# Two-layer modulated block with attention, convolution and Fourier branches, sigmoid gated

A Trainium2 kernel in Tile, and a series of changes to it. Each change is traced through the code, then its result is given.

The host code builds a list of jobs, and `run` walks it, loading weight tiles, splitting them into high and low F32R parts and then tracing each job's body. Most matrix products use three matmuls per block (high·high, low·high, high·low) that accumulate in PSUM; the Scalar engine makes the high parts and the Vector or GpSimd engine the low parts. The gate products of `pair` use seven block products in place of eight, with token sums made by `sums` and `last_sum` and weight sums made by `Sum` steps. Large buffers share the tags "A" to "F" and are taken over by later stages, while `tmp`, `row`, `aux` and `mm` tiles rotate through pools. The framework derives every semaphore from tile accesses; `tc.issue_after` and `pe` only add ordering.

## The inputs

The reference program's inputs, by name, type and shape:

~~~text
x_prompt: float32 [1, 128, 1024]
x_sample: float32 [1, 512, 1024]
cache_k: float32 [1, 2, 128, 2, 64]
cache_v: float32 [1, 2, 128, 2, 64]
c: float32 [1, 1024]
c_ctx: float32 [1024]
w_mod: float32 [2, 1024, 3072]
b_mod: float32 [2, 3072]
w_in: float32 [2, 1024, 7424]
sink: float32 [2, 8]
conv_w: float32 [2, 3, 512]
w_branch: float32 [2, 3, 512, 1024]
w_o: float32 [2, 1024, 1024]
ln_g: float32 [2, 1024]
ln_b: float32 [2, 1024]
~~~

## The kernel

This version passes the check below. Parts that the changes do not touch are left out, as marked.

~~~python
from contextlib import ExitStack
import numpy as np
import concourse.bacc as bacc
import concourse.bass as bass
import concourse.tile as tile
from concourse import mybir
from concourse.bass_utils import run_bass_kernel_spmd
from concourse.masks import make_identity
F32 = mybir.dt.float32
F32R = mybir.dt.float32r
AF = mybir.ActivationFunctionType
ALU = mybir.AluOpType
PSUM = bass.MemoryType.PSUM
DRAM = bass.MemoryType.DRAM
L = 2
D = 1024
NT = 5
TOK = 640
NK = 8
CH = 58
NEG = -1e30
N_RAW = 6
N_HL = 5
EPS = 1e-6
ALPHA = (2 * L) ** 0.25
C_Q, C_K, C_V, C_ZA, C_CB, C_CC, C_CX, C_ZB, C_FX, C_ZC, C_G = 0, 4, 5, 6, 10, 14, 18, 22, 26, 30, 34
KEYBLK = (0, 1, 3, 4, 5)
WINDOW = ((0, 3), (0, 4), (1, 5), (2, 5))
MASKPOS = (3, 1, 1, 0)
POOL_UNITS = ("w1_4_0", "w1_4_1")
def body(nc, tc, I, O, ctx):
    def pool(name, bufs, **kw):
        return ctx.enter_context(tc.tile_pool(name=name, bufs=bufs, **kw))
# ... lines 34 to 43 left out
    def tmp(name, dt=F32):
        return tp.tile([128, 1024], dt, name=name, tag="tmp")
    def row(name, dt=F32):
        return tq.tile([128, 643], dt, name=name, tag="row")
    def mmt(name):
        return pm.tile([128, 1024], F32, name=name, tag="mm")
    def aux(name):
        return pa.tile([128, 512], F32, name=name, tag="aux")
    def small(name, w=4):
        return sp.tile([128, w], F32, name=name, tag=f"s{w}")
    def fr(ap):
        return ap.bitcast(F32)
    def copy(out, in_):
        nc.scalar.activation(out, in_, AF.Copy)
    def sub(out, a, b):
        nc.vector.tensor_tensor(out=out, in0=a, in1=b, op=ALU.subtract)
    def mul(out, a, b):
        nc.vector.tensor_tensor(out=out, in0=a, in1=b, op=ALU.mult)
    def add(out, a, b):
        nc.vector.tensor_tensor(out=out, in0=a, in1=b, op=ALU.add)
    def split(h, l, x):
        copy(h, x)
        sub(l, x, fr(h))
    x_in = I["x"]
    condT = cst.tile([128, NK, 2], F32, name="condT")
    nc.scalar.dma_start(out=condT, in_=I["cond"])
    bmod = cst.tile([128, L, 24], F32, name="bmod")
    nc.scalar.dma_start(out=bmod, in_=I["b_mod"])
    pick = cst.tile([128, 2], F32, name="pick")
    nc.scalar.dma_start(out=pick, in_=I["pick"])
    ident = cst.tile([128, 128], F32, name="ident")
    make_identity(nc, ident)
    convw = cst.tile([128, L, 4, 3], F32, name="convw")
    sink = cst.tile([128, L, 8], F32, name="sink")
    nhalf = cst.tile([128, 1], F32, name="nhalf")
    nc.vector.memset(nhalf, -0.5)
    fold = cst.tile([128, 128], F32, name="fold")
    scond = cst.tile([128, NK, 2], F32, name="scond")
    nc.scalar.activation(scond, condT, AF.Sigmoid)
    mul(scond, scond, condT)
    scond32 = cst.tile([128, NK, 32], F32, name="scond32")
    nc.vector.memset(scond32, 0.0)
    nc.vector.tensor_copy(out=scond32[:, :, 0:2], in_=scond)
    modT = cst.tile([128, L, 24, 2], F32, name="modT")
    mask = cst.tile([128, 768], mybir.dt.bfloat16, name="mask")
    trig = cst.tile([128, 2, 3, 128], F32R, name="trig")
    def late_constants():
        nc.gpsimd.dma_start(out=fold, in_=I["fold"])
        nc.gpsimd.dma_start(out=sink, in_=I["sink"].partition_broadcast(128))
        nc.gpsimd.dma_start(out=convw, in_=I["conv_w"])
        nc.gpsimd.dma_start(out=mask, in_=I["mask"])
        nc.gpsimd.dma_start(out=trig, in_=I["trig"])
    act = big.tile([128, NT, 2, NK, 128], F32R, name="act", tag="act")
    xs = dp.tile([NT, 128, D], F32, name="xs")
    def shift(l, j, s):
        return modT[:, l, 2 * j, s:s + 1]
    def scale(l, j, s):
        return modT[:, l, 2 * j + 1, s:s + 1]
    class Raw:
        def __init__(self, src, nm):
            self.src, self.nm, self.tile = src, nm, None
            self.stage = build_stage[0]
        def load(self):
            self.tile = wr.tile([128, 512], F32, name=f"raw{self.nm}", tag="raw")
            if self.src is not None:
                nc.sync.dma_start(out=self.tile, in_=self.src)
    class Split:
        def __init__(self, raw, nm, frees):
            self.raws, self.nm, self.frees = [raw], nm, frees
        def emit(self, eng):
            raw = self.raws[0].tile
            self.hl = wp.tile([128, 2, 512], F32R, name=f"hl{self.nm}", tag="hl")
            copy(self.hl[:, 0], raw)
            eng.tensor_tensor(out=self.hl[:, 1], in0=raw, in1=fr(self.hl[:, 0]), op=ALU.subtract)
    class Sum:
        def __init__(self, out, a, b, frees=()):
            self.raws, self.frees = [out, a, b], frees
        def emit(self, eng):
            out, a, b = self.raws
            sub(out.tile, a.tile, b.tile)
# ... lines 124 to 127 left out
        def raw(self, i):
            return self.raws[i].tile
        def w(self, z, k):
            return self.units[k // 4].hl[:, z, (k % 4) * 128:(k % 4 + 1) * 128]
    def load(src, n, nm, plain=False):
        raws = [Raw(src[:, i * 512:(i + 1) * 512], f"{nm}_{i}") for i in range(n)]
        if plain:
            return Load(raws, frees=raws)
        return Load(raws, [Split(r, r.nm, [r]) for r in raws])
    jobs = []
    stage, build_stage = [0], [0]
    def next_stage():
        build_stage[0] += 1
    def open_stage():
        stage[0] += 1
    def job(body, load=None):
        jobs.append((load, body))
    def run():
        raws = [r for ld, _ in jobs if ld for r in ld.raws]
        steps = [x for ld, _ in jobs if ld for x in ld.steps]
        loaded = done = split = raw_live = hl_live = 0
        for i, (ld, bd) in enumerate(jobs):
            while i >= 3:
                if loaded < len(raws) and raws[loaded].stage <= stage[0] and raw_live < N_RAW:
                    raws[loaded].load()
                    loaded += 1
# ... lines 154 to 157 left out
                x = steps[done]
                if any(r.tile is None for r in x.raws):
                    break
                if isinstance(x, Sum):
                    x.emit(nc.vector)
                elif hl_live < N_HL:
                    behind = () if split == 4 or split > 7 else ("xT",) if split < 4 else ("hi", "lo")
                    with ExitStack() as st:
                        for name in behind:
                            st.enter_context(tc.issue_after(last[name].ins))
                        x.emit(nc.gpsimd if x.nm in POOL_UNITS else nc.vector)
                    split += 1
                    hl_live += 1
                else:
                    break
                raw_live -= len(x.frees)
                done += 1
            if ld:
                assert all(hasattr(u, "hl") for u in ld.units) and all(r.tile is not None for r in ld.raws), i
                bd(ld)
                hl_live -= len(ld.units)
# ... lines 179 to 181 left out
    def mod_scale(l, n):
        if n < 4:
            d = modT[:, l, n * 4 + 1:(n + 1) * 4:2, :]
            nc.vector.tensor_scalar(out=d, in0=d, scalar1=1.0, scalar2=None, op0=ALU.add)
    mod_acc = {}
    def mod_add(acc, k, w):
        for c in range(2):
            if k == 0:
                nc.vector.tensor_scalar(out=acc[:, c], in0=w, scalar1=scond[:, k, c:c + 1],
                                        scalar2=None, op0=ALU.mult)
            else:
                nc.vector.scalar_tensor_tensor(out=acc[:, c], in0=w, scalar=scond[:, k, c:c + 1],
                                               in1=acc[:, c], op0=ALU.mult, op1=ALU.add)
    def mod_sum(l, n, acc):
        flip = tmp(f"modf{l}{n}")
        nc.vector.transpose(out=flip, in_=acc.rearrange("p s n -> p (s n)"))
        part = sp.tile([128, 2, 4, 4], F32, name=f"modg{l}{n}", tag="s32")
# ... lines 199 to 208 left out
        mod_scale(l, n)
    def mod_steps(groups, acc, raws):
        todo = [(l, n, k) for l, n in groups for k in range(NK)]
        def fetch(i):
            if i < len(todo):
                l, n, k = todo[i]
                nc.sync.dma_start(out=raws()[i % len(raws())],
                                  in_=I["w_mod"][l * 6 + n - 4, k // 2, :, (k % 2) * 512:(k % 2 + 1) * 512])
        def step(i):
            def body():
                l, n, k = todo[i]
                if i == 0:
                    for j in range(len(raws()) - 1):
                        fetch(j)
                fetch(i + len(raws()) - 1)
                mod_add(acc(), k, raws()[i % len(raws())])
                if k == NK - 1:
                    mod_sum(l, n, acc())
            return body
        return [step(i) for i in range(len(todo))]
# ... lines 229 to 234 left out
        def body():
            l, n, kp = p
            if kp == 0:
                mod_acc[l, n] = tmp(f"moda{l}{n}").rearrange("p (s n) -> p s n", s=2)
            if p not in mod_raw:
                mod_load(p)
            if ahead:
                mod_load(ahead)
            for i in range(2):
                mod_add(mod_acc[l, n], 2 * kp + i, mod_raw[p][:, i * 512:(i + 1) * 512])
            if kp == 3:
                mod_sum(l, n, mod_acc[l, n])
        return body
    last = {}
    def moments(nm, x=None, st=None):
        if st is None:
            st = sp.tile([128, 2, 6], F32, name=f"st{nm}", tag="s12")
# ... lines 252 to 259 left out
    def norm(x, out, nm, on_act=False):
        mu, rs = moments(nm, x)
        if on_act:
            off = small(f"of{nm}", 1)
            nc.vector.tensor_scalar(out=off, in0=mu, scalar1=rs, scalar2=-1.0, op0=ALU.mult, op1=ALU.mult)
            nc.scalar.activation(out, x, AF.Identity, scale=rs, bias=off)
            return
        nc.vector.tensor_scalar(out=out, in0=x, scalar1=mu, scalar2=rs, op0=ALU.subtract, op1=ALU.mult)
    def pe(ins):
        tc.keep_in_program_order(ins)
    def transposed(xn, nm, pin=False):
        halves = []
        for i in range(2):
            ps = aux(f"tr{nm}{i}")
            for j in range(4):
                a = (4 * i + j) * 128
                tr = nc.tensor.transpose(ps[:, j * 128:(j + 1) * 128], xn[:, a:a + 128], ident)
                if pin:
                    pe(tr)
            halves.append(ps)
        return halves
    def make_h(l, t, xn, pin=False):
# ... lines 282 to 284 left out
        for j in range(NK):
# ... lines 286 to 291 left out
            if j % 4 == 3:
                hi, lo = act[:, t, 0, j - 3:j + 1], act[:, t, 1, j - 3:j + 1]
                w = v[:, (j - 3) * 128:(j + 1) * 128].rearrange("p (k c) -> p k c", c=128)
                last["h"] = nc.scalar.activation(hi, w, AF.Copy)
                if t == 3 or t < 4 and j == 7:
                    nc.gpsimd.tensor_tensor(out=lo, in0=w, in1=fr(hi), op=ALU.subtract)
                else:
                    sub(lo, w, fr(hi))
    GROUPS = ((0, 2, 256, 512), (2, 5, 512, 896))
    GROUPS3 = ((0, 2, 256, 512), (2, 4, 512, 768), (4, 5, 768, 896))
    first = {}
    def load_mod(j):
        if j % 2 == 0:
            tag = "ADEF"[j // 2]
            first["w"] = big.tile([128, 5120 if tag in "AD" else 4096], F32, name=f"rawm0{j}", tag=tag)
        first[j] = first["w"][:, j % 2 * 2048:(j % 2 + 1) * 2048]
        for i in range(2):
            nc.sync.dma_start(out=first[j][:, i * 1024:(i + 1) * 1024], in_=I["w_mod0"][2 * j + i])
    def start():
        first["x"] = big.tile([128, NT, D], F32, name="x0", tag="B")
        for t in range(NT):
            nc.sync.dma_start(out=first["x"][:, t], in_=x_in[t])
        for j in range(3):
            load_mod(j)
    ON_ACT = (1, 3)
    def start_norm():
        xT = first["xT"] = big.tile([128, NK, TOK], F32, name="xT0", tag="C")
        for t in range(NT):
            xn = tmp(f"xn0{t}")
            norm(first["x"][:, t], xn, f"h0{t}", t in ON_ACT)
            for i, ps in enumerate(transposed(xn, f"0{t}")):
                last["xT"] = nc.scalar.activation(xT[:, 4 * i:4 * i + 4, t * 128:(t + 1) * 128], ps.rearrange("p (k c) -> p k c", c=128), AF.Copy)
    early = {}
    def part(l, c, k, group, half=None):
        ps, ld = early[l, c]
        t0, t1, a, b = group
        mh, ml = act[:, t0:t1, 0, k], act[:, t0:t1, 1, k]
        for i, (z, m) in enumerate(((0, mh), (1, mh), (0, ml))):
            if half in (None, i // 2):
                pe(nc.tensor.matmul(ps[:, a:b], lhsT=ld.w(z, k), rhs=m, start=k == i == 0,
                                    stop=k == NK - 1 and i == 2))
    def begin_kv(l):
        for c in (C_K, C_V):
            early[l, c][0] = mmt(f"p{l}_{c}")
    def step(k, both=(C_K, C_V)):
        if k == 0:
            begin_kv(0)
        for c in both:
            for g in GROUPS:
                part(0, c, k, g)
    def between(S):
        begin_kv(1)
        def tokens(c, g):
            for k in range(NK):
                part(1, c, k, GROUPS3[g])
        tokens(C_K, 0)
        tokens(C_V, 0)
        tokens(C_K, 1)
        with tc.issue_after(last["h"].ins):
            make_h(1, 4, S["xn", 4], True)
        tokens(C_V, 1)
        for z in range(2):
            for k in range(NK):
                part(1, C_K, k, GROUPS3[2], z)
        tokens(C_V, 2)
    def mod_rows(j):
        pr = aux(f"modp{j}")
        for k in range(NK):
            c = 32 * (k % 4)
            pe(nc.tensor.matmul(pr[c:c + 32, 0:256], lhsT=scond32[:, k], rhs=first[j][:, k * 256:(k + 1) * 256],
                                start=k < 4, stop=k >= 4, tile_position=(0, c)))
        first["r", j] = row(f"modr{j}")[:, 0:256]
        copy(first["r", j], pr[:, 0:256])
    def mod_columns(j):
        rows = first["r", j]
        ps = aux(f"modq{j}")
        for i in range(2):
            pe(nc.tensor.matmul(ps[:, 2 * i:2 * i + 2], lhsT=rows[:, i * 128:(i + 1) * 128], rhs=pick,
                                start=True, stop=True))
        add(modT[:, 0, 2 * j], ps[:, 0:2], bmod[:, 0, 2 * j:2 * j + 1].broadcast_to([128, 2]))
        nc.vector.scalar_tensor_tensor(out=modT[:, 0, 2 * j + 1], in0=ps[:, 2:4], scalar=1.0,
                                       in1=bmod[:, 0, 2 * j + 1:2 * j + 2].broadcast_to([128, 2]),
                                       op0=ALU.add, op1=ALU.add)
        start_h(j)
    def start_rest():
        for i in range(3, NK):
            load_mod(i)
        for i in range(NK + 2):
            if i < NK:
                mod_rows(i)
            if 0 < i <= NK:
                mod_columns(i - 1)
            if i > 1:
                step(i - 2)
    def start_h(j):
        xT = first["xT"]
        for s, a, b in ((0, 0, 512), (1, 512, 640)):
            v = xT[:, j, a:b]
            nc.vector.tensor_scalar(out=v, in0=v, scalar1=scale(0, j, s), scalar2=shift(0, j, s),
                                    op0=ALU.mult, op1=ALU.add)
        x = xT[:, j].rearrange("p (t q) -> p t q", q=128)
        last["hi"] = nc.scalar.activation(act[:, :, 0, j], x, AF.Copy)
        last["lo"] = nc.vector.tensor_tensor(out=act[:, :, 1, j], in0=x, in1=fr(act[:, :, 0, j]), op=ALU.subtract)
    def product(ps, ld, nk, moving):
        for k in range(nk):
# ... lines 397 to 402 left out
    def inproj(l, c, use):
        ld = load(I["w_in"][l, c], 2, f"w{l}_{c}")
        def body(ld):
            if c in (C_K, C_V):
                use(early[l, c][0][:, 256:896])
                return
            use(product(mmt(f"p{l}_{c}"), ld, NK, lambda k, i, t0, t1: act[:, t0:t1, i, k]))
        if c in (C_K, C_V):
            early[l, c] = [None, ld]
        job(body, ld)
    def branch(l, b, c, y, use):
        def body(ld):
            use(product(mmt(f"pb{l}_{b}_{c}"), ld, 4, lambda k, i, t0, t1: y()[:, k, i, t0 * 128:t1 * 128]))
        job(body, load(I["w_branch"][l, b, c], 1, f"b{l}_{b}_{c}"))
# ... lines 417 to 421 left out
    def layer(l):
        S = {}
# ... lines 424 to 431 left out
        def begin():
            S["Q"] = big.tile([128, 8, TOK], F32R, name=f"Q{l}", tag="A")
            KV = big.tile([128, 5120], F32R, name=f"KV{l}", tag="B")
            S["KS"] = KV[:, 0:3072].rearrange("p (v s k) -> p v s k", v=2, s=2)
            S["VS"] = KV[:, 3072:4608].rearrange("p (b v s d) -> p b v s d", b=6, v=2, s=2)
            ropet = big.tile([128, 5120], F32, name=f"rope{l}", tag="D")
# ... lines 438 to 443 left out
            szt = big.tile([128, 4096], F32, name=f"sz{l}", tag="F")
            S["sz"] = szt[:, :4 * TOK].rearrange("p (c t) -> p c t", c=4)
            S["ya"] = big.tile([128, 4, 2, TOK], F32R, name=f"ya{l}", tag="C")
            P = big.tile([128, 5120], F32, name=f"P{l}", tag="E")
# ... lines 448 to 452 left out
            def body():
                if l:
                    with tc.issue_after(last["h"].ins if hasattr(last["h"], "ins") else last["h"]):
                        f()
                else:
                    f()
# ... lines 459 to 493 left out
        def use_q(c):
            def use(ps):
                Q = S["Q"]
# ... lines 497 to 509 left out
        def scores(u):
            def body():
                t, kv = u // 2, u % 2
                nm = f"{l}{t}{kv}"
                Q, KS, P = S["Q"], S["KS"], S["P"][:, u % 2]
                tok = slice(t * 128, (t + 1) * 128)
                b0, b1 = WINDOW[t] if t < 4 else (5, 6)
                W = (b1 - b0) * 128
# ... lines 518 to 557 left out
        def values(u):
            def body():
                t, kv = u // 2, u % 2
                nm = f"{l}{t}{kv}"
                VS, P = S["VS"], S["P"][:, u % 2]
# ... lines 563 to 587 left out
        def filler(c, use):
            fill.append((c, use))
# ... lines 590 to 597 left out
        def conv(j):
            def use_cc(ps):
                if j == 0:
                    S["yb"] = big.tile([128, 4, 2, TOK], F32R, name=f"yb{l}", tag="D")
# ... lines 602 to 635 left out
        side = mod_steps(((0, 4), (0, 5), (1, 0)) if l == 0 else (), lambda: S["moda"], lambda: S["modr"])
        def beside(n):
            for _ in range(n):
                if side:
                    job(side.pop(0))
# ... lines 641 to 655 left out
        def begin_fourier():
            S["dft"] = big.tile([128, 2, 3, 514], F32R, name=f"dft{l}", tag="E")
            nc.gpsimd.dma_start(out=S["dft"], in_=I["dft"])
            S["yc"] = big.tile([128, 4, 2, TOK], F32R, name=f"yc{l}", tag="A")
        job(begin_fourier)
        def use_fx(g):
            def use(ps):
                nm = f"{l}{g}"
                x = row(f"fx{nm}")
                copy(x[:, :TOK], ps)
                f = row(f"ff{nm}")
                add(f[:, 1:256], x[:, 1:256], x[:, 511:256:-1])
                sub(f[:, 257:512], x[:, 1:256], x[:, 511:256:-1])
                nc.gpsimd.tensor_copy(out=f[:, 0:512:256], in_=x[:, 0:512:256])
                nc.gpsimd.tensor_copy(out=f[:, 512:640], in_=x[:, 512:640])
                fh = row(f"fh{nm}", F32R)
                fl = row(f"fl{nm}", F32R)
                split(fh[:, :TOK], fl[:, :TOK], f[:, :TOK])
                S["f", g] = fh, fl
            return use
        def channels(g):
            def body():
                nm = f"{l}{g}"
                fh, fl = S["f", g]
                p1, p2, p3 = (aux(f"f{i}{nm}") for i in (1, 2, 3))
                for blk, out, c in ((0, p1[:, 0:256], 0), (1, p1[:, 256:512], 0), (2, p2[:, 0:256], None),
                                    (3, p2[:, 256:512], 1), (4, p3[:, 0:256], None)):
                    a = slice(blk * 128, blk * 128 + 128)
                    if c is None:
                        th, tl = (trig[:, z, 0:2].rearrange("p c k -> p (c k)") for z in range(2))
                        nc.tensor.matmul(out, lhsT=fh[:, a], rhs=th, start=True, stop=False)
                        nc.tensor.matmul(out, lhsT=fh[:, a], rhs=tl, start=False, stop=False)
                        nc.tensor.matmul(out, lhsT=fl[:, a], rhs=th, start=False, stop=True)
                    else:
                        nc.tensor.matmul(out, lhsT=fh[:, a], rhs=trig[:, :, c], start=True, stop=False)
                        nc.tensor.matmul(out[:, 0:128], lhsT=fl[:, a], rhs=trig[:, 0, c], start=False, stop=True)
                ah = tmp(f"ah{nm}", F32R)
                al = tmp(f"al{nm}", F32R)
                def two(t, a):
                    return t[:, a:a + 256].rearrange("p (b k) -> p b k", k=128)
                pv = p1.rearrange("p (b z k) -> p z b k", b=2, z=2)
                split(two(ah, 0), two(al, 0), pv[:, 0])
                split(ah[:, 256:640], al[:, 256:640], p2[:, 0:384])
                split(ah[:, 640:896], al[:, 640:896], p3[:, 0:256])
                add(two(al, 0), fr(two(al, 0)), pv[:, 1])
                add(al[:, 512:640], fr(al[:, 512:640]), p2[:, 384:512])
                S["a", g] = ah, al
            return body
        def positions(g):
            def body():
# ... lines 706 to 723 left out
                for a, c in ((640, 0), (768, 2)):
                    s = slice(a, a + 128)
                    nc.tensor.matmul(o2[:, 256:512], lhsT=ah[:, s], rhs=trig[:, :, c], start=c == 0, stop=False)
                    nc.tensor.matmul(pr, lhsT=al[:, s], rhs=trig[:, 0, c], start=False, stop=c == 2)
                sc = S["sc"]
                y = row(f"fy{nm}")
                copy(y[:, 0:257], ev[:, 0:257])
                copy(y[:, 511:256:-1], ev[:, 1:256])
                nc.scalar.activation(y[:, 512:640], o2[:, 384:512], AF.Copy, scale=2.0)
                add(y[:, 0:256], od, y[:, 0:256])
                sub(y[:, 511:256:-1], y[:, 511:256:-1], od[:, 1:256])
                nc.vector.scalar_tensor_tensor(out=y[:, 512:640], in0=pr, scalar=2.0, in1=y[:, 512:640],
                                               op0=ALU.mult, op1=ALU.add)
                nc.vector.scalar_tensor_tensor(out=sc[:, :TOK], in0=y[:, :TOK], scalar=1.0 / 256, in1=sc[:, :TOK],
                                               op0=ALU.mult, op1=ALU.mult)
                split(S["yc"][:, g, 0], S["yc"][:, g, 1], sc[:, :TOK])
            return body
        def use_zc(g):
            def use(ps):
                S["sc"] = silu(ps, f"zc{l}{g}")
            return use
        def begin_sums():
            tb = big.tile([128, 2, 2, 4, 320], F32R, name=f"tb{l}", tag="B")
            S["T"] = [tb[:, 0], tb[:, 1], big.tile([128, 4096], F32R, name=f"tf{l}", tag="F")[:, :2560].rearrange(
                "p (z k n) -> p z k n", z=2, k=4)]
        def block(kh, q, half, z):
            return act[:, :, z, 4 * kh + 2 * q:4 * kh + 2 * q + 2, 64 * half:64 * half + 64]
        def as_block(t):
            return t[:, :TOK].rearrange("p (k t i) -> p t k i", k=2, i=64)
        def whole(out, kh, q, half):
            add(as_block(out), fr(block(kh, q, half, 0)), fr(block(kh, q, half, 1)))
        def sums(q):
            def body():
                def put(i, t):
                    hi, lo = (S["T"][i][:, z, 2 * q:2 * q + 2].rearrange("p k n -> p (k n)") for z in range(2))
                    split(hi, lo, t[:, :TOK])
                a, b, c = row(f"ta{l}{q}"), row(f"tb{l}{q}"), tmp(f"tc{l}{q}")
                whole(a, 0, q, 1)
                whole(b, 0, q, 0)
                whole(c, 1, q, 1)
                sub(b[:, :TOK], a[:, :TOK], b[:, :TOK])
                add(a[:, :TOK], c[:, :TOK], a[:, :TOK])
                add(c[:, :TOK], c[:, :TOK], b[:, :TOK])
                put(1, c)
                put(0, b)
                put(2, a)
            return body
        def last_sum():
            for q in range(2):
                a, b = row(f"td{l}{q}"), row(f"te{l}{q}")
                whole(a, 1, q, 0)
                hi, lo = (S["T"][1][:, z, 2 * q:2 * q + 2].rearrange("p k n -> p (k n)") for z in range(2))
                add(b[:, :TOK], fr(hi), fr(lo))
                sub(a[:, :TOK], a[:, :TOK], b[:, :TOK])
                split(block(0, q, 1, 0), block(0, q, 1, 1), as_block(a))
        def quarter(t, half):
            return t.rearrange("p (t h i) -> p t h i", h=2, i=64)[:, :, half]
        def pair(b, m, between=()):
# ... lines 782 to 786 left out
            def old(half, kh):
                return lambda k, z: act[:, :, z, 4 * kh + k, 64 * half:64 * half + 64]
            def new(i):
                return lambda k, z: S["T"][i][:, z, k]
            def seventh(bank, moving, first, then):
                def body(ld):
                    if first:
                        ps[bank] = aux(f"{bank}{nm}")
                    out = ps[bank][:, :320]
                    for k in range(4):
                        for i, (z, y) in enumerate(((0, 0), (0, 1), (1, 0))):
                            nc.tensor.matmul(out, lhsT=ld.w(z, k), rhs=moving(k, y), start=first and k == i == 0,
                                             stop=k == 3 and i == 2, skip_group_check=True)
                    then(out.rearrange("p (t i) -> p t i", i=64))
                return body
            def keep(i, half):
                def then(out):
                    if not G:
                        if b == 0:
                            if m == 0:
                                S["ga"] = big.tile([128, NK, TOK], F32, name=f"ga{l}", tag="A")
                            G.extend(S["ga"][:, 2 * m + j] for j in range(2))
                        else:
                            G.extend(row(f"gs{nm}{j}")[:, :TOK] for j in range(2))
                        for j in range(2):
                            S["g", b, 2 * m + j] = G[j]
                    copy(quarter(G[i], half), out)
                return then
            def plus(i, half):
                return lambda out: add(quarter(G[i], half), out, quarter(G[i], half))
            def sigmoid(o, i):
                nc.scalar.activation(o, i, AF.Sigmoid)
            def last_y(out):
                sigmoid(quarter(G[1], 0), out)
                sigmoid(quarter(G[1], 1), quarter(G[1], 1))
            def last_z(out):
                plus(0, 1)(out)
                sigmoid(G[0], G[0])
            def u3(out):
                keep(1, 1)(out)
                plus(1, 1)(ps["z"][:, :320].rearrange("p (t i) -> p t i", i=64))
            def hl(raw, frees, i):
                return Split(raw, f"g{nm}p{i}", frees)
            job(seventh("y", old(0, 0), True, keep(0, 0)), Load([a11, a21, a22, s3, a12], [hl(a11, [], 1)]))
            job(seventh("x", old(0, 1), True, plus(0, 0)), Load([], [hl(a12, [], 2)]))
            job(seventh("y", new(1), False, keep(0, 1)),
                Load([], [Sum(s3, a21, a11), Sum(a21, a21, a22), Sum(a11, a11, a21), hl(a11, [], 6)]))
            job(seventh("z", new(0), True, lambda out: None), Load([], [hl(a21, [a21], 5)]))
            job(seventh("y", new(2), False, u3), Load([], [hl(s3, [s3], 7)]))
            if between:
                between[0]()
            job(seventh("y", lambda k, z: act[:, :, z, k, 64:128], False, last_y), Load([], [hl(a22, [a22], 4)]))
            job(seventh("z", old(1, 1), False, last_z), Load([], [Sum(a12, a12, a11, [a11]), hl(a12, [a12], 3)]))
            if between:
                between[1]()
        def use_p(b, c):
            def use(ps):
                if b == 1 and c == 0:
                    S["mg"] = big.tile([128, NK, TOK], F32, name=f"mg{l}", tag="E")
# ... lines 846 to 849 left out
                mul(sg, ps, sg)
                add(mg, mg, sg)
                if b == 0:
                    split(act[:, :, 0, c], act[:, :, 1, c], mg.rearrange("p (t q) -> p t q", q=128))
            return use
        wo = S["wo"] = {}
        def load_wo(i, tg, q):
            def body(ld):
                if q == 0:
                    flat = tg == "F"
                    w = big.tile([128, 2, 4, 512] if flat else [128, 5120], F32R, name=f"wo{l}{i}", tag=tg)
                    wo[i] = w if flat else w[:, :4096].rearrange("p (s k n) -> p s k n", s=2, k=4)
                w = wo[i]
                for z in range(2):
                    split(w[:, 0, 2 * q + z], w[:, 1, 2 * q + z], ld.raw(z))
            job(body, load(I["w_o"][l, i // 2, (i % 2) * 2 + q], 2, f"o{l}{i}{q}", True))
        fm = {}
        def begin_mod():
            t = big.tile([128, 4096], F32, name="modf", tag="F")
            fm["a"] = t[:, :1024].rearrange("p (s n) -> p s n", s=2)
            fm["r"] = [t[:, 1024 + 512 * i:1536 + 512 * i] for i in range(6)]
        if l == 0:
            side.extend(mod_steps(((1, 1),), lambda: fm["a"], lambda: fm["r"]))
            job(begin_mod)
        inproj(l, C_FX, use_fx(0))
        beside(2)
        inproj(l, C_FX + 1, use_fx(1))
        beside(2)
        for g in range(4):
            job(channels(g))
            beside(1)
            inproj(l, C_ZC + g, use_zc(g))
            if g == 3:
                job(last_sum)
            beside(1)
            job(positions(g))
            if g < 2:
                inproj(l, C_FX + g + 2, use_fx(g + 2))
            if g == 1:
                beside(99)
                job(begin_sums)
                job(sums(0))
            if g == 2:
                job(sums(1))
        pieces = [(1, n, kp) for n in ((2, 3) if l == 0 else (4, 5)) for kp in range(4)]
        def piece():
            if pieces:
                p = pieces.pop(0)
                job(mod_piece(p, pieces[0] if pieces else None))
        before = None
        for b, y in ((1, "yb"), (2, "yc"), (0, "ya")):
            for m in range(4):
                def product_of(i, b_m=before):
                    b, m, y = b_m
                    branch(l, b, 2 * m + i, lambda: S[y], use_p(b, 2 * m + i))
                pair(b, m, [lambda i=i, f=product_of: f(i) for i in range(2)] if before else ())
                before = (b, m, y) if b else None
                piece()
                if b == 2 and 1 <= m < 3:
                    load_wo(0, "D", m - 1)
        for c in range(NK):
            branch(l, 0, c, lambda: S["ya"], use_p(0, c))
            if c < 4:
                load_wo(*((1, "B", 0), (1, "B", 1), (2, "F", 0), (2, "F", 1))[c])
        load_wo(3, "A", 0)
        load_wo(3, "A", 1)
        def load_x(t):
            nc.sync.dma_start(out=S["xr"][:, t], in_=(x_in if l == 0 else xs)[t])
        def begin_out():
            S["xr"] = big.tile([128, NT, 1024], F32, name=f"xr{l}", tag="E")
            rowt = big.tile([128, 5120], F32, name=f"rows{l}", tag="C")
            rows = S["rows"] = rowt[:, :4096].rearrange("p (r n) -> p r n", r=4)
            def gates(s):
                nc.sync.dma_start(out=rows[:, s], in_=S["gates"][s].partition_broadcast(128))
# ... lines 924 to 929 left out
        def gate_rows():
# ... lines 931 to 934 left out
            S["gates"] = dp.tile([2, D], F32, name=f"gates{l}")
# ... lines 936 to 939 left out
        def is_last(t):
            return l == L - 1 and t == NT - 1
# ... lines 942 to 945 left out
            def body():
                for a, b in halves(t, n):
                    ps = aux(f"o{l}{t}{a}")[:, :b - a]
                    for k in range(NK):
                        w = wo[n * 2 + k // 4][:, :, k % 4, a - n * 512:b - n * 512]
                        nc.tensor.matmul(ps, lhsT=act[:, t, 0, k], rhs=w[:, 0], start=k == 0, stop=False)
                        nc.tensor.matmul(ps, lhsT=act[:, t, 0, k], rhs=w[:, 1], start=False, stop=False)
                        nc.tensor.matmul(ps, lhsT=act[:, t, 1, k], rhs=w[:, 0], start=False, stop=k == NK - 1)
                    out_ps[t, a] = ps
            return body
        def residual(t, n):
            def body():
                width = 256 if is_last(t) else 512
                if n == 0:
                    st = small(f"sto{l}{t}", 32)[:, 0:24] if is_last(t) else small(f"sto{l}{t}", 12)
                    S["st", t] = st.rearrange("p (g s) -> p g s", s=6)
                o = tmp(f"oy{l}{t}{n}")
                for a, b in halves(t, n):
                    x = S["xr"][:, t, a:b]
                    mul(o[:, :b - a], out_ps[t, a], S["rows"][:, 0 if t < 4 else 1, a:b])
                    nc.vector.scalar_tensor_tensor(out=x, in0=x, scalar=ALPHA, in1=o[:, :b - a],
                                                   op0=ALU.mult, op1=ALU.add)
                    for c in range(a, b, width):
                        nc.vector.bn_stats(out=S["st", t][:, c // width], in_=S["xr"][:, t, c:c + width])
            return body
        def finish(t):
            def body():
                rows, r = S["rows"], S["xr"][:, t]
                mu, rs = moments(f"o{l}{t}", st=S["st", t])
                parts = (slice(0, 512), slice(512, 1024)) if is_last(t) else (slice(0, 1024),)
                for c in parts:
                    nc.vector.scalar_tensor_tensor(out=r[:, c], in0=r[:, c], scalar=mu, in1=rows[:, 2, c],
                                                   op0=ALU.subtract, op1=ALU.mult)
                for i, c in enumerate(parts):
                    nc.vector.scalar_tensor_tensor(out=r[:, c], in0=r[:, c], scalar=rs, in1=rows[:, 3, c],
                                                   op0=ALU.mult, op1=ALU.add)
                    if l:
                        (nc.scalar if i else nc.sync).dma_start(out=(O["y_sample"][t] if t < 4 else O["y_prompt"])[:, c],
                                                                in_=r[:, c])
                if l == 0:
                    nc.sync.dma_start(out=xs[t], in_=r)
                    S["xn", t] = tmp(f"xn1{t}")
                    norm(r, S["xn", t], f"h1{t}", t < 4)
# ... lines 989 to 996 left out
        for t in range(NT):
# ... lines 998 to 1001 left out
            if t < NT - 2:
                job(lambda t=t: load_x(t + 2))
            if 0 < t < NT - 1:
                job(oproj(t + 1, 0))
                next_h(t - 1)
            if t == NT - 1 and l == 0:
                next_h(t - 1, True)
            job(finish(t))
            if t == 1:
                job(open_stage)
        if l == 0:
            job(lambda: between(S))
        next_stage()
    job(start)
    job(start_norm)
    job(lambda: None)
    job(start_rest)
    def gated_constants():
        with tc.issue_after(last["lo"].ins):
            late_constants()
    job(gated_constants)
    for l in range(L):
        layer(l)
    run()
def constants():
    f = np.float32
    r = np.arange(128)
    tri_p = np.where(r[None, :] >= r[:, None], 0.0, NEG)
    tri_n = np.where(r[None, :] <= r[:, None], 0.0, NEG)
    z = np.zeros((128, 128))
    mask = np.concatenate([z, tri_p, z, z, tri_n, z], axis=1).astype(f)
    tok = np.arange(512)
    inv = (f(10000.0) ** (-np.arange(16, dtype=f) / f(16))).astype(f)
    rope = np.zeros((128, 2, 512), f)
    for p in range(128):
        d = p % 64
        pos = (tok // 64 if d < 32 else tok % 64).astype(f)
        ang = (pos * inv[d % 16]).astype(f).astype(np.float64)
        rope[p, 0] = np.cos(ang)
        rope[p, 1] = np.sin(ang) * (-1.0 if d % 32 < 16 else 1.0)
    def parts(a):
# ... lines 1043 to 1045 left out
        m, e = np.frexp(a - h)
        lo = np.ldexp(np.rint(m * 4096.0) / 4096.0, e)
        return h.astype(f), lo.astype(f)
    a = 2 * np.pi * ((r[:, None] * r[None, :]) % 128) / 128
    th, tl = parts(np.stack([np.cos(a), np.sin(a), -np.sin(a)], axis=1))
    trig = np.stack([th, tl], axis=1)
    s, k = np.arange(256), np.arange(258)
    b = 2 * np.pi * ((s[:, None] * k[None, :]) % 512) / 512
    big = np.concatenate([np.cos(b), -np.sin(b[:, :256])], axis=1).reshape(2, 128, 514).transpose(1, 0, 2)
    alt = np.zeros((128, 1, 514))
    alt[0, 0, :258] = np.where(k % 2 == 0, 1.0, -1.0)
    bh, bl = parts(np.concatenate([big, alt], axis=1))
    dft = np.stack([bh, bl], axis=1)
    import ml_dtypes
    fold = (r[:, None] % 32 == r[None, :] % 32).astype(f)
    mask = mask.astype(ml_dtypes.bfloat16)
    pick = (r[:, None] % 32 == np.arange(2)[None, :]).astype(f)
    return dict(fold=fold, pick=pick, mask=mask, rope=rope, trig=np.ascontiguousarray(trig), dft=np.ascontiguousarray(dft))
def lay_out(x_prompt, x_sample, cache_k, cache_v, c, c_ctx, w_mod, b_mod, w_in, sink, conv_w,
            w_branch, w_o, ln_g, ln_b):
    A = lambda v: np.asarray(v)
    C = np.ascontiguousarray
    perm = np.concatenate([np.arange(64) + 64 * h for g in range(4) for h in (g, 4 + g)])
    w_in = A(w_in)
    cols = np.arange(w_in.shape[2])
    cols[768:1280] = 768 + perm
    w_in = w_in[:, :, cols].reshape(L, NK, 128, CH, 128).transpose(0, 3, 2, 1, 4).reshape(L, CH, 128, 1024)
    w_branch = A(w_branch)
    w_branch = np.stack([w_branch[:, 0][:, perm], w_branch[:, 1], w_branch[:, 2]], axis=1)
    w_branch = w_branch.reshape(L, 3, 4, 128, 8, 128).transpose(0, 1, 4, 3, 2, 5).reshape(L, 3, 8, 128, 512)
    w_o = A(w_o).reshape(L, 4, 2, 128, 2, 512).transpose(0, 4, 1, 3, 2, 5).reshape(L, 2, 4, 128, 1024)
    blk = np.arange(24)
    blk[:16] = [b % 2 * 8 + b // 2 for b in range(16)]
    mcols = (blk[:, None] * 128 + np.arange(128)[None, :]).reshape(-1)
    w_mod = A(w_mod)[:, :, mcols]
    w_mod0 = w_mod[0, :, :2048].reshape(2, 4, 128, 8, 256).transpose(3, 0, 2, 1, 4).reshape(16, 128, 1024)
    w_mod = w_mod.reshape(L, 4, 2, 128, 6, 512).transpose(0, 4, 1, 3, 2, 5).reshape(L * 6, 4, 128, 1024)[4:]
    cond = np.stack([A(c)[0], A(c_ctx)], axis=1).reshape(NK, 128, 2).transpose(1, 0, 2)
    b_mod = A(b_mod)[:, mcols].reshape(L, 24, 128).transpose(2, 0, 1)
    conv_w = A(conv_w).reshape(L, 3, 4, 128).transpose(3, 0, 2, 1)
    x = np.concatenate([A(x_sample)[0].reshape(4, 128, D), A(x_prompt)], axis=0)
    d = dict(x=C(x), cond=C(cond), b_mod=C(b_mod), conv_w=C(conv_w), sink=C(A(sink).reshape(16)),
             w_in=C(w_in), w_branch=C(w_branch), w_o=C(w_o), w_mod=C(w_mod), w_mod0=C(w_mod0),
             cache_k=C(A(cache_k)[0].reshape(L, 128, 128)), cache_v=C(A(cache_v)[0].reshape(L, 128, 128)),
             ln_g=C(A(ln_g)), ln_b=C(A(ln_b)))
    d.update(constants())
    return d
OUTS = dict(y_prompt=(128, D), y_sample=(4, 128, D), new_k=(L, 128, 128), new_v=(L, 128, 128))
def build(arrays):
    nc = bacc.Bacc("TRN2", target_bir_lowering=False, num_devices=1, dynamic_dma_scratch_size=2048)
    I = {k: nc.dram_tensor("in_" + k, v.shape, mybir.dt.from_np(v.dtype), kind="ExternalInput").ap()
         for k, v in arrays.items()}
    O = {k: nc.dram_tensor("out_" + k, s, F32, kind="ExternalOutput").ap() for k, s in OUTS.items()}
# ... lines 1099 to 1109 left out
~~~

## The check

Each version is built for the chip and then run in the instruction-level simulator with its race detector on. The run must end, and the outputs must be finite and agree with the reference within bounds. A version can fail by a data race (a PSUM bank conflict among them), a semaphore race, a deadlock, NaN or inf, wrong values, a read of memory that it has not written, or a refusal by the build. The simulator fills memory that was never written with NaN and refuses most reads of bytes that still belong to an earlier tile. Tile gives a tile its slot at its first write; tiles of one tag take their slots in the order in which the code first writes them, while other ready work may be reordered; a deadlock over slots is found when the kernel is built.

## Change 1, to the kernel above

~~~diff
--- before.py
+++ after.py
@@ -814,11 +814,11 @@
                 return then
             def plus(i, half):
                 return lambda out: add(quarter(G[i], half), out, quarter(G[i], half))
-            def sigmoid(o, i):
-                nc.scalar.activation(o, i, AF.Sigmoid)
+            def sigmoid(o, i, scale=1.0):
+                nc.scalar.activation(o, i, AF.Sigmoid, scale=scale)
             def last_y(out):
-                sigmoid(quarter(G[1], 0), out)
-                sigmoid(quarter(G[1], 1), quarter(G[1], 1))
+                sigmoid(quarter(G[1], 0), out, -1.0)
+                sigmoid(quarter(G[1], 1), quarter(G[1], 1), -1.0)
             def last_z(out):
                 plus(0, 1)(out)
                 sigmoid(G[0], G[0])
~~~

The change gives `sigmoid` a `scale` argument and passes -1.0 in both calls of `last_y`, leaving `last_z` at the default. Two things are to be checked: whether the sums reaching `last_y` in `out` and in `quarter(G[1], 1)` are the negatives of the gate inputs, and whether the sum that `last_z` leaves in `G[0]` carries the sign its unscaled `sigmoid` needs.

`Sum.emit` runs `sub(out.tile, a.tile, b.tile)`, so from the third job of `pair` on `s3` is a21-a11, `a21` is a21-a22 and `a11` is a11-a21+a22. Name the blocks of `act` by channel half and token half: B11, B12, B21, B22. `sums` puts T0=B12-B11, T1=B22+T0 and T2=B22+B12; `last_sum` stores B21-T1. At `last_y` bank "y", started once, holds a11·B11 + (a11-a21+a22)·T1 + (a21-a11)·T2 + a22·(B21-T1). The a11 terms cancel and a21·B11+a22·B21 remains, the gate input itself. `u3` took "y" one term earlier and added "z", (a21-a22)·T0, which gives a21·B12+a22·B22. Neither sum is a negative.

`last_z` adds (a21-a22)·T0 + (a12-a11+a21-a22)·B22 to the second half of `G[0]`, which becomes a11·B12+a12·B22. Its unscaled `sigmoid` is right.

With scale -1.0 `G[1]` therefore holds one minus the gate. `keep` files it as column 2m+1 of every branch, in both layers. Layer 0's output is wrong, and layer 1's keys, values and results follow from it.

Verdict: it gives wrong values.

Result: the version gave wrong values.

~~~text
output 0 (1, 128, 1024): relative error 7.895e-02 (under 2e-2 is asked for); farthest at (0, 68, 95): -43.82636260986328 for -26.375329971313477
output 1 (1, 512, 1024): relative error 1.890e-01 (under 2e-2 is asked for); farthest at (0, 365, 483): 23.55735969543457 for -10.620020866394043
output 2 (1, 2, 128, 2, 64): relative error 5.252e-02 (under 2e-2 is asked for); farthest at (0, 1, 118, 0, 38): 1.0435529947280884 for 1.7046658992767334
output 3 (1, 2, 128, 2, 64): relative error 5.203e-02 (under 2e-2 is asked for); farthest at (0, 1, 0, 0, 19): -0.03913161903619766 for -0.5908280611038208
~~~

## Change 2, to the kernel above

~~~diff
--- before.py
+++ after.py
@@ -69,7 +69,7 @@
     nc.scalar.dma_start(out=condT, in_=I["cond"])
     bmod = cst.tile([128, L, 24], F32, name="bmod")
     nc.scalar.dma_start(out=bmod, in_=I["b_mod"])
-    pick = cst.tile([128, 2], F32, name="pick")
+    pick = cst.tile([4, 2], F32, name="pick")
     nc.scalar.dma_start(out=pick, in_=I["pick"])
     ident = cst.tile([128, 128], F32, name="ident")
     make_identity(nc, ident)
@@ -81,9 +81,8 @@
     scond = cst.tile([128, NK, 2], F32, name="scond")
     nc.scalar.activation(scond, condT, AF.Sigmoid)
     mul(scond, scond, condT)
-    scond32 = cst.tile([128, NK, 32], F32, name="scond32")
-    nc.vector.memset(scond32, 0.0)
-    nc.vector.tensor_copy(out=scond32[:, :, 0:2], in_=scond)
+    scond4 = cst.tile([128, NK, 4], F32R, name="scond4")
+    split(scond4[:, :, 0:2], scond4[:, :, 2:4], scond)
     modT = cst.tile([128, L, 24, 2], F32, name="modT")
     mask = cst.tile([128, 768], mybir.dt.bfloat16, name="mask")
     trig = cst.tile([128, 2, 3, 128], F32R, name="trig")
@@ -321,6 +320,11 @@
             norm(first["x"][:, t], xn, f"h0{t}", t in ON_ACT)
             for i, ps in enumerate(transposed(xn, f"0{t}")):
                 last["xT"] = nc.scalar.activation(xT[:, 4 * i:4 * i + 4, t * 128:(t + 1) * 128], ps.rearrange("p (k c) -> p k c", c=128), AF.Copy)
+    ON_POOL = ((3, 1), (4, 1), (5, 1), (6, 1))
+    DIRECT = (0, 1)
+    ORDER = (("p", 0), ("a", 1), ("q", 0), ("b", 1), ("p", 2), ("q", 1), ("s", 0), ("p", 3), ("q", 2), ("s", 1), ("p", 4), ("q", 3), ("s", 2),
+             ("p", 5), ("q", 4), ("s", 3), ("p", 6), ("q", 5), ("p", 7), ("q", 6), ("s", 4), ("q", 7), ("s", 5),
+             ("k", 6), ("v", 6), ("k", 7), ("v", 7))
     early = {}
     def part(l, c, k, group, half=None):
         ps, ld = early[l, c]
@@ -354,20 +358,48 @@
             for k in range(NK):
                 part(1, C_K, k, GROUPS3[2], z)
         tokens(C_V, 2)
-    def mod_rows(j):
-        pr = aux(f"modp{j}")
-        for k in range(NK):
-            c = 32 * (k % 4)
-            pe(nc.tensor.matmul(pr[c:c + 32, 0:256], lhsT=scond32[:, k], rhs=first[j][:, k * 256:(k + 1) * 256],
-                                start=k < 4, stop=k >= 4, tile_position=(0, c)))
-        first["r", j] = row(f"modr{j}")[:, 0:256]
-        copy(first["r", j], pr[:, 0:256])
+    def mod_split(j):
+        if j in DIRECT or j >= NK:
+            return
+        for i in range(2):
+            w = first[j][:, i * 1024:(i + 1) * 1024]
+            wh = tmp(f"modw{j}{i}", F32R)
+            if "lo" not in first:
+                first["lo"] = big.tile([128, 5120], F32R, name="modlo", tag="B")
+            at = first["at"] = (first.get("at", -1024) + 1024) % 5120
+            wl = first["lo"][:, at:at + 1024]
+            copy(wh, w)
+            eng = nc.gpsimd if (j, i) in ON_POOL else nc.vector
+            lo = eng.tensor_tensor(out=wl, in0=w, in1=fr(wh), op=ALU.subtract)
+            if eng is nc.gpsimd:
+                last["pool"] = lo
+            first["z", j, i] = wh, wl
+    def mod_rows(j, part=None):
+        if part != 1:
+            first["p", j] = aux(f"modp{j}")
+        pr = first["p", j]
+        if j in DIRECT:
+            for k in range(NK) if part is None else range(4 * part, 4 * part + 4):
+                pe(nc.tensor.matmul(pr[0:2, 0:256], lhsT=scond[:, k, :], rhs=first[j][:, k * 256:(k + 1) * 256],
+                                    start=k == 0, stop=k == NK - 1))
+        else:
+            for i in range(2):
+                for zi, z in enumerate(first["z", j, i]):
+                    for k in range(4):
+                        pe(nc.tensor.matmul(pr[0:4, 0:256], lhsT=scond4[:, 4 * i + k],
+                                            rhs=z[:, k * 256:(k + 1) * 256],
+                                            start=i == k == zi == 0, stop=i == zi == 1 and k == 3))
+        if part == 0:
+            return
+        n = 2 if j in DIRECT else 4
+        first["r", j] = row(f"modr{j}")[0:n, 0:256]
+        copy(first["r", j], pr[0:n, 0:256])
     def mod_columns(j):
         rows = first["r", j]
         ps = aux(f"modq{j}")
         for i in range(2):
-            pe(nc.tensor.matmul(ps[:, 2 * i:2 * i + 2], lhsT=rows[:, i * 128:(i + 1) * 128], rhs=pick,
-                                start=True, stop=True))
+            pe(nc.tensor.matmul(ps[:, 2 * i:2 * i + 2], lhsT=rows[:, i * 128:(i + 1) * 128],
+                                rhs=pick[0:2 if j in DIRECT else 4], start=True, stop=True))
         add(modT[:, 0, 2 * j], ps[:, 0:2], bmod[:, 0, 2 * j:2 * j + 1].broadcast_to([128, 2]))
         nc.vector.scalar_tensor_tensor(out=modT[:, 0, 2 * j + 1], in0=ps[:, 2:4], scalar=1.0,
                                        in1=bmod[:, 0, 2 * j + 1:2 * j + 2].broadcast_to([128, 2]),
@@ -376,13 +408,19 @@
     def start_rest():
         for i in range(3, NK):
             load_mod(i)
-        for i in range(NK + 2):
-            if i < NK:
-                mod_rows(i)
-            if 0 < i <= NK:
-                mod_columns(i - 1)
-            if i > 1:
-                step(i - 2)
+        with tc.issue_after(last["xT"].ins):
+            mod_split(2)
+        for op, j in ORDER:
+            if op == "p":
+                mod_rows(j)
+                if j > 1:
+                    mod_split(j + 1)
+            elif op in "ab":
+                mod_rows(j, 0 if op == "a" else 1)
+            elif op == "q":
+                mod_columns(j)
+            else:
+                step(j, {"s": (C_K, C_V), "k": (C_K,), "v": (C_V,)}[op])
     def start_h(j):
         xT = first["xT"]
         for s, a, b in ((0, 0, 512), (1, 512, 640)):
@@ -1017,7 +1055,7 @@
     job(lambda: None)
     job(start_rest)
     def gated_constants():
-        with tc.issue_after(last["lo"].ins):
+        with tc.issue_after(last["pool"].ins):
             late_constants()
     job(gated_constants)
     for l in range(L):
@@ -1059,7 +1097,7 @@
     import ml_dtypes
     fold = (r[:, None] % 32 == r[None, :] % 32).astype(f)
     mask = mask.astype(ml_dtypes.bfloat16)
-    pick = (r[:, None] % 32 == np.arange(2)[None, :]).astype(f)
+    pick = np.tile(np.eye(2, dtype=f), (2, 1))
     return dict(fold=fold, pick=pick, mask=mask, rope=rope, trig=np.ascontiguousarray(trig), dft=np.ascontiguousarray(dft))
 def lay_out(x_prompt, x_sample, cache_k, cache_v, c, c_ctx, w_mod, b_mod, w_in, sink, conv_w,
             w_branch, w_o, ln_g, ln_b):
~~~

The change computes the layer-0 modulation rows from `scond4` and split weights, or `scond` for `DIRECT` columns, in the sequence of `ORDER`. Two things are to be checked: whether `modlo` in tag "B" and the `tmp`, `aux` and `row` tiles get slots in code order without a cycle, and whether the rows in `pr`, folded by the four-row `pick`, sum to the full product.

Tag "B" holds `x0`, then `modlo`. The last reads of `x0` are the `norm` calls in `start_norm`, traced before `mod_split(2)` and needing nothing from it. `modlo` has five slices; half (4, 1) is the first to reuse one, that of (2, 0), and `mod_rows(2)` stands before `mod_split(4)`. `mod_split(j + 1)` follows `mod_rows(j)`, so two `modw` tiles are live, as many as `ah` and `al` in `channels`. In `aux` only `modp1` outlives its call, from "a" to "b", with `modq0` between: two banks, as "y" and "z" need in `pair`. At most two `modr` rows are live, like `fh` and `fl`. Every slot wait points back in code order. The PSUM page limits a start flag's clearing to its own bank, so `modq0` leaves the half sum in `modp1` alone.

`scond4` holds high parts in columns 0:2 and low parts in 2:4. Sixteen matmuls, one start flag, cover 8 chunks times `wh` and `wl`. `pick` adds rows r and r+2, giving (high+low)·(wh+wl). `DIRECT` columns use `scond` unsplit over 8 chunks and `pick[0:2]`, an identity. In `ORDER` each `step(j)` stands after `mod_columns(j)`, whose `start_h(j)` writes chunk j of `act`.

Verdict: it passes the check.

Result: the version passed the check.

## Change 3, on top of change 2

~~~diff
--- before.py
+++ after.py
@@ -164,7 +164,7 @@
                     with ExitStack() as st:
                         for name in behind:
                             st.enter_context(tc.issue_after(last[name].ins))
-                        x.emit(nc.gpsimd if x.nm in POOL_UNITS else nc.vector)
+                        x.emit(nc.gpsimd if split < 4 or x.nm in POOL_UNITS else nc.vector)
                     split += 1
                     hl_live += 1
                 else:
~~~

The change moves the low-part subtraction of the first four `Split` units from `nc.vector` to `nc.gpsimd`. Two things are to be checked: whether the GpSimd order of these subtractions, the `ON_POOL` ones and `late_constants` is free of a wait cycle over `raw`, `hl` and `tmp` slots, and whether each `hl[:, 1]` is complete before `part` reads it through `ld.w(1, k)`.

`run` emits these four units before the body of `start_rest`, and the first write of each `hl` stays `copy(self.hl[:, 0], raw)` on the Scalar engine, so slots are taken in the order of the version it starts from. Each new GpSimd subtraction waits for its `raw` load and its copy; the copies stand behind the last `xT` activation, from `start_norm`. No `ON_POOL` result enters that chain. Among the `ON_POOL` halves, (4, 1) waits for `mod_rows(2)` to free its `modlo` slice, and both halves of 2 come from Vector. (5, 1) waits for `mod_rows(3)`, fed by (3, 1); (6, 1) waits for `mod_rows(4)`, fed by (4, 1). `late_constants` stands behind (6, 1), and `start_rest` reads none of its tiles. Every wait points to earlier code, so no circle closes.

`part` reads `hl[:, 1]` through `ld.w(1, k)` at i = 1. The write is traced first, so the framework makes TensorE wait on GpSimd's completion, which the GPSIMD page defines as data landed in SBUF. All three operands are in SBUF, and the fp32 difference is the same one.

Verdict: it passes the check.

Result: the version passed the check.

## Change 4, to the kernel above

~~~diff
--- before.py
+++ after.py
@@ -752,6 +752,8 @@
             return t[:, :TOK].rearrange("p (k t i) -> p t k i", k=2, i=64)
         def whole(out, kh, q, half):
             add(as_block(out), fr(block(kh, q, half, 0)), fr(block(kh, q, half, 1)))
+        def minus(out, a, b):
+            nc.vector.scalar_tensor_tensor(out=out, in0=a, scalar=-1.0, in1=b, op0=ALU.mult, op1=ALU.subtract)
         def sums(q):
             def body():
                 def put(i, t):
@@ -761,9 +763,9 @@
                 whole(a, 0, q, 1)
                 whole(b, 0, q, 0)
                 whole(c, 1, q, 1)
-                sub(b[:, :TOK], a[:, :TOK], b[:, :TOK])
-                add(a[:, :TOK], c[:, :TOK], a[:, :TOK])
-                add(c[:, :TOK], c[:, :TOK], b[:, :TOK])
+                sub(b[:, :TOK], b[:, :TOK], a[:, :TOK])
+                sub(a[:, :TOK], c[:, :TOK], a[:, :TOK])
+                minus(c[:, :TOK], c[:, :TOK], b[:, :TOK])
                 put(1, c)
                 put(0, b)
                 put(2, a)
~~~

The change adds `minus`, which computes -a - b, and rewrites the three combinations of `a`, `b` and `c` in `sums`. Two things are to be checked: whether the values put into `S["T"]` are the combinations that the weight units in `pair` multiply, and whether `last_sum`, which subtracts `S["T"][1]` from a block of `act`, still forms the operand its `seventh` job needs.

Name the blocks of `act` by channel half and token half: `a` starts as B12, `b` as B11, `c` as B22. The new lines give T0=B11-B12, T2=B22-B12 and, through `minus`, T1=B12-B11-B22. The `Sum` steps in `pair` are untouched: a11-a21+a22 multiplies T1, a21-a11 multiplies T2 and a21-a22 multiplies T0. In bank "y" at `last_y` the factor of a11 is B11+T1-T2. It must be 0 and is 2·(B12-B22). The factor of a21 is T2-T1. It must be B11 and is B11+2·(B22-B12). The weights and the sums no longer belong together.

`last_sum` stores B21-T1 over B12's block, where a22 multiplies it. The factor of a22 in "y" is T1+(B21-T1), which is B21 for any T1, so this operand still does its part.

`out` in `last_y` therefore carries an extra 2·(a11-a21)·(B12-B22), and the sums in the second halves of `G[0]` and `G[1]` are off too. Only the first half of `G[0]`, made without T, is right. The wrong gates weight the branches in both layers, so layer 1's keys and values and both final outputs are wrong.

Verdict: it gives wrong values.

Result: the version gave wrong values.

~~~text
output 0 (1, 128, 1024): relative error 9.251e-02 (under 2e-2 is asked for); farthest at (0, 118, 771): -25.60325813293457 for -4.4254937171936035
output 1 (1, 512, 1024): relative error 2.187e-01 (under 2e-2 is asked for); farthest at (0, 199, 483): 49.551177978515625 for 3.4847464561462402
output 2 (1, 2, 128, 2, 64): relative error 6.029e-02 (under 2e-2 is asked for); farthest at (0, 1, 118, 0, 38): 0.5826480388641357 for 1.7046658992767334
output 3 (1, 2, 128, 2, 64): relative error 6.092e-02 (under 2e-2 is asked for); farthest at (0, 1, 118, 1, 31): 0.46348321437835693 for 1.3818628787994385
~~~
